# A change to a kernel

A Trainium2 kernel in Tile. Each change is traced through the code before it is run; then its result is given, and at the end why.

## The inputs

From the reference program:

~~~python
D_MODEL = 1024
BATCH = 1
SEQ = 2048
DEPTH = 1
MIX_WIDTH = D_MODEL
GLA_HEADS = 4
GLA_DK = 64
GLA_DV = 128
GLA_QK = GLA_HEADS * GLA_DK
GLA_V = GLA_HEADS * GLA_DV
GLA_GATE_RANK = 16
GLA_GATE_NORM = 16.0
HGRN_HEADS = 4
HGRN_DF = 128
HGRN_DV = 128
HGRN_F = HGRN_HEADS * HGRN_DF
HGRN_V = HGRN_HEADS * HGRN_DV
D_FF = 4 * D_MODEL
CHUNK = 64
EPS = 1e-6
IN_SPLITS = (GLA_QK, GLA_QK, GLA_V, GLA_V, GLA_GATE_RANK, HGRN_F, HGRN_F, HGRN_V, HGRN_V)
IN_COLS = sum(IN_SPLITS)
kernel_name = "hybrid_gla_hgrn2_sandwich_block"
_drawn_inputs = setup_inputs
def setup_inputs(seed: int = 0) -> dict:
    key = jax.random.key(seed)
    ks = jax.random.split(key, 16)
    f32 = jnp.float32
    def nrm(k, shape, fan_in):
        return jax.random.normal(k, shape, f32) * (fan_in ** -0.5)
    def gain(k, shape):
        return 1.0 + 0.02 * jax.random.normal(k, shape, f32)
    return {
        "x": jax.random.normal(ks[0], (BATCH, SEQ, D_MODEL), f32),
        "w_in": nrm(ks[1], (DEPTH, D_MODEL, IN_COLS), D_MODEL),
        "w_gk_up": nrm(ks[2], (DEPTH, GLA_GATE_RANK, GLA_QK), GLA_GATE_RANK),
        "b_gk": 0.02 * jax.random.normal(ks[3], (DEPTH, GLA_QK), f32),
        "gla_norm_w": gain(ks[4], (DEPTH, GLA_V)),
        "hgrn_norm_w": gain(ks[5], (DEPTH, HGRN_V)),
        "hgrn_lower_bounds": 0.01 * jax.random.normal(ks[6], (DEPTH + 1, HGRN_F), f32),
        "w_out": nrm(ks[7], (DEPTH, MIX_WIDTH, D_MODEL), MIX_WIDTH),
        "pre_mix_norm": gain(ks[8], (DEPTH, D_MODEL)),
        "post_mix_norm": gain(ks[9], (DEPTH, D_MODEL)),
        "pre_mlp_norm": gain(ks[10], (DEPTH, D_MODEL)),
        "post_mlp_norm": gain(ks[11], (DEPTH, D_MODEL)),
        "w_up": nrm(ks[12], (DEPTH, D_MODEL, D_FF), D_MODEL),
        "w_down": nrm(ks[13], (DEPTH, D_FF, D_MODEL), D_FF),
    }
def setup_inputs(seed=0):
    import zlib
    import numpy as np
    out = dict(_drawn_inputs(seed))
    spreads = {}
    factors = {'b_gk': 8.0,
     'gla_norm_w': 74.749,
     'hgrn_norm_w': 70.787,
     'hgrn_lower_bounds': 56.634,
     'post_mix_norm': 10.173,
     'pre_mlp_norm': 41.018,
     'post_mlp_norm': 58.079}
    for name, (base, spread) in spreads.items():
        noise = np.random.default_rng([zlib.crc32(name.encode()), seed]).standard_normal(out[name].shape)
        drawn = base * np.exp(spread * noise) if base else spread * noise
        out[name] = __import__('jax').numpy.asarray(drawn.astype(out[name].dtype))
    for name, factor in factors.items():
        out[name] = (out[name] * factor).astype(out[name].dtype)
    return out
~~~

## The kernel

This version passes the check below. Lines that stand in the diff are not repeated here, as marked.

~~~python
from contextlib import ExitStack
import numpy as np
import concourse.bass as bass
from concourse import mybir
F32 = mybir.dt.float32
F32R = mybir.dt.float32r
I32 = mybir.dt.int32
AF = mybir.ActivationFunctionType
ALU = mybir.AluOpType
AX = mybir.AxisListType
PSUM = bass.MemoryType.PSUM
DRAM = bass.MemoryType.DRAM
P = 128
T = 2048
D = 1024
KT = D // P
FF = 4096
# ... lines 18 to 23 stand in the diff
GLA_SCALE = 1.0 / 16.0
GQ, GK, GV, GG, GLR, HQ, HF, HI, HG = 0, 256, 512, 1024, 1536, 1552, 2064, 2576, 3088
class Layer:
    def __init__(self, tc, io, consts, exact):
# ... lines 28 to 44 stand in the diff
        return hi, lo
    def mm3(self, out, a, b, i, n):
        mm = self.nc.tensor.matmul
# ... lines 48 to 258 stand in the diff
            nc.vector.tensor_max(flag, flag, f)
            nc.vector.tensor_scalar_mul(f, r[:, 0, :], -1.0)
            nc.vector.tensor_max(flag, flag, f)
            nc.vector.tensor_copy(r[:, 1, :], mid)
            nc.scalar.activation(r, r, AF.Exp, scale=scale)
            nc.vector.tensor_scalar(g, g, LIMIT / scale, -LIMIT / scale, ALU.min, ALU.max)
            e = self.ct()
            nc.scalar.activation(e, g, AF.Exp, scale=-scale)
# ... lines 267 to 329 stand in the diff
                for h in range(2):
                    rows = slice(64 * h, 64 * h + 64)
                    nc.tensor.matmul(U[rows, cols], kT[:, j * P + 64 * h:j * P + 64 * h + 64],
                                     v[:, j, h * P:(h + 1) * P], start=True, stop=True)
            else:
                nc.tensor.matmul(U[:, cols], kT[:, cols], v[:, j, i * P:(i + 1) * P], start=True, stop=True)
        S = self.S[si]
        St = self.ct()
        for j in range(NCH):
            cols = slice(j * P, (j + 1) * P)
            dst = St[:, (j + 1) * P:(j + 2) * P] if j < NCH - 1 else S
            if self.exact:
                if j == 0:
                    nc.vector.tensor_copy(St[:, cols], S)
                nc.vector.tensor_scalar_mul(dst, St[:, cols], r[:, 0, j:j + 1])
                nc.vector.tensor_add(dst, dst, U[:, cols])
            else:
                if j == 0:
                    nc.vector.tensor_scalar_mul(St[:, cols], S, r[:, 1, 0:1])
                nc.vector.tensor_add(dst, St[:, cols], U[:, cols])
                if j < NCH - 1:
                    nc.vector.tensor_scalar(dst, dst, r[:, 0, j:j + 1], r[:, 1, j + 1:j + 2], ALU.mult, ALU.mult)
                else:
# ... lines 353 to 417 stand in the diff
                st = self.ct()
                nc.scalar.activation(st, tr, AF.Copy)
                nc.sync.dma_start(
# ... lines 421 to 513 stand in the diff
    with ExitStack() as ctx:
        ent = ctx.enter_context
        cp = ent(tc.tile_pool(name="consts", bufs=1))
        dp = ent(tc.tile_pool(name="scratch", bufs=1, space=DRAM))
        c = {}
        def load(key, shape, dt=F32):
            c[key] = cp.tile(shape, dt, name=f"c_{key}")
            nc.sync.dma_start(c[key], io[key])
        def const(key, shape, val):
# ... lines 523 to 530 stand in the diff
        const("flag_b", [P, NCH], 0.0)
        const("fmin", [P, 1], 1.0)
# ... lines 533 to 540 stand in the diff
            nc.vector.tensor_scalar(w[:, NCH:2 * NCH], c["flag_b"], LIMIT, None, ALU.is_le)
            nc.vector.tensor_scalar(w[:, 2 * NCH:], c["fmin"], 2.0 ** -60, None, ALU.is_ge)
            cnt = cp.tile([P, 1], F32, name="fl_cnt")
            nc.vector.tensor_reduce(cnt, w, AX.X, ALU.add)
            tot = fps.tile([1, 1], F32, name="fl_tot")
            nc.tensor.matmul(tot, c["ones"][:, 0:1], cnt, start=True, stop=True)
            toti = cp.tile([1, 1], I32, name="fl_int")
            nc.vector.tensor_copy(toti, tot)
            good = P * (2 * NCH + 1)
# ... lines 550 to 557 stand in the diff
    out = {}
    x = a["x"].reshape(T, D)
    out["x"] = x
    out["xT"] = np.ascontiguousarray(x.T)
    out["w_in"] = a["w_in"][0]
    out["w_gk_up"] = a["w_gk_up"][0]
    out["b_gk"] = np.ascontiguousarray(a["b_gk"].reshape(2, P).T)
    out["norm_w"] = np.ascontiguousarray(
        np.concatenate([a["gla_norm_w"][0], a["hgrn_norm_w"][0]]).reshape(8, P).T)
    out["hgrn_lower_bounds"] = np.ascontiguousarray(a["hgrn_lower_bounds"].reshape(2, 4, P).transpose(2, 1, 0))
    out["w_out"] = a["w_out"][0]
    for k in ("pre_mix_norm", "pre_mlp_norm"):
        out[k] = np.ascontiguousarray(a[k].reshape(KT, P).T)
    for k in ("post_mix_norm", "post_mlp_norm"):
        out[k] = a[k].reshape(1, D)
# ... lines 573 to 584 stand in the diff
            m = (i // (2 * h) == j // (2 * h)) & (i % (2 * h) >= h) & (j % (2 * h) < h)
        else:
            m = i == j
        lm.append(np.tile(m.astype(np.int32), (1, NCH)))
    out["lmask"] = np.stack(lm)
    return out
def kernel(**inputs):
    import concourse.bacc as _bacc
    import concourse.tile as _tile
    from concourse.bass_utils import run_bass_kernel_spmd as _run
    nc = _bacc.Bacc("TRN2", target_bir_lowering=False, num_devices=1)
    arrays, io = {}, {}
    for name, a in _layout(inputs).items():
        arrays[f"in_{name}"] = a
        io[name] = nc.dram_tensor(f"in_{name}", a.shape, mybir.dt.from_np(a.dtype), kind="ExternalInput").ap()
    io["out"] = nc.dram_tensor("out_0", (T, D), F32, kind="ExternalOutput").ap()
    with _tile.TileContext(nc) as tc:
        build(tc, io)
    r = _run(nc, [arrays], core_ids=[0])
    return r.results[0]["out_0"].reshape(1, T, D)
~~~

## The check

Each version is built for the chip and then run in the instruction-level simulator with its race detector on. The run must end, and the outputs must be finite and agree with the reference within bounds. A version can fail by a data race, a semaphore race, a deadlock, NaN or inf, wrong values, a read of memory that it has not written, or a refusal by the build. The simulator fills memory that was never written with NaN and refuses most reads of bytes that still belong to an earlier tile. Tile gives a tile its slot at its first write; tiles of one tag take their slots in the order in which the code first writes them, while other ready work may be reordered; a deadlock over slots is found when the kernel is built.

## Change 1, to the kernel above

~~~diff
--- before.py
+++ after.py
@@ -18,6 +18,10 @@
 TB = 512
 NBLK = T // TB
 NCH = TB // P
+TM = 1024
+GF = 2
+NG = FF // P // GF
+WM = 528
 EPS = 1e-6
 LIMIT = 64.0
 LEVELS = (64, 32, 16, 8, 4, 2, 1, 0)
@@ -28,17 +32,40 @@
         self.tc, self.nc, self.io, self.c, self.exact = tc, tc.nc, io, consts, exact
         self.tag = "x" if exact else "f"
         self.n = 0
+    def run(self, h1d, h2d):
+        tc = self.tc
+        with ExitStack() as ctx:
+            self.sb = ctx.enter_context(tc.tile_pool(name=f"sb{self.tag}", bufs=1))
+            self.ps = ctx.enter_context(tc.tile_pool(name=f"ps{self.tag}", bufs=1, space=PSUM))
+            self.mixer(h1d, h2d)
+            self.mlp(h1d, h2d)
     def name(self, s):
         self.n += 1
         return f"{s}_{self.tag}{self.n}"
-    def t(self, pool, shape, tag, dt=F32, bufs=None):
-        kw = {} if bufs is None else {"bufs": bufs}
-        return pool.tile(shape, dt, tag=tag, name=self.name(tag), **kw)
-    def split(self, hi, lo, raw, gain=None):
-        nc = self.nc
+    SLOTS = {"act": 32, "ws": 4, "wsr": 2, "wm": 16, "wmr": 2, "wide": 8, "ct": 14}
+    def t(self, shape, tag, dt=F32, bufs=None):
+        n = self.SLOTS[tag] if bufs is None else bufs
+        if self.exact and tag in ("ct", "wmr"):
+            n -= 1
+        return self.sb.tile(shape, dt, tag=tag, name=self.name(tag), bufs=n)
+    def ct(self):
+        return self.t([P, TB], "ct")
+    def aslot(self):
+        return self.t([P, TB], "act", F32R)
+    def zp(self):
+        return self.ps.tile([P, TB], F32, tag="zp", name=self.name("zp"), bufs=4)
+    def at(self):
+        return self.ps.tile([P, TB], F32, tag="at", name=self.name("at"), bufs=4)
+    def static(self, key, shape):
+        tl = self.sb.tile(shape, F32, name=self.name(key), bufs=1)
+        self.nc.sync.dma_start(tl, self.io[key])
+        return tl
+    def split(self, hi, lo, raw, gain=None, eng=None):
+        nc = self.nc
+        eng = nc.vector if eng is None else eng
         if gain is None:
             nc.scalar.activation(hi, raw, AF.Copy)
-            nc.vector.tensor_sub(lo, raw, hi.bitcast(F32))
+            eng.tensor_sub(lo, raw, hi.bitcast(F32))
         else:
             nc.scalar.activation(hi, raw, AF.Copy, scale=gain)
             nc.vector.scalar_tensor_tensor(lo, raw, gain, hi.bitcast(F32), ALU.mult, ALU.subtract)
@@ -48,211 +75,208 @@
         mm(out, a[0], b[0], start=i == 0, stop=False)
         mm(out, a[0], b[1], start=False, stop=False)
         mm(out, a[1], b[0], start=False, stop=i == n - 1)
-    def rstd(self, pool, ss, width, n):
-        nc = self.nc
-        ms = self.t(pool, [P, n], "ms", bufs=4)
+    def rstd(self, ss, width, n):
+        nc = self.nc
+        ms = self.t([P, n], "ms", bufs=4)
         nc.vector.tensor_scalar(ms, ss, 1.0 / width, EPS, ALU.mult, ALU.add)
-        r = self.t(pool, [P, n], "rs", bufs=4)
+        r = self.t([P, n], "rs", bufs=8)
         nc.gpsimd.tensor_tensor(r, ms, self.c["neghalf"][:, :n], ALU.pow)
         return r
-    def sigmoid(self, out, e):
-        nc = self.nc
-        nc.vector.tensor_scalar_add(e, e, 1.0)
-        nc.vector.reciprocal(out, e)
+    def sigmoid(self, out, z):
+        nc = self.nc
+        nc.scalar.activation(out, z, AF.Exp, scale=-1.0)
+        nc.scalar.activation(out, out, AF.Ln, bias=1.0)
+        nc.scalar.activation(out, out, AF.Exp, scale=-1.0)
     def mixer(self, h1d, h2d):
-        tc, nc, io, c = self.tc, self.nc, self.io, self.c
-        with ExitStack() as ctx:
-            ent = ctx.enter_context
-            self.act = ent(tc.tile_pool(name=f"act{self.tag}", bufs=1))
-            self.wp = ent(tc.tile_pool(name=f"wp{self.tag}", bufs=1))
-            self.tp = ent(tc.tile_pool(name=f"tp{self.tag}", bufs=1))
-            self.sp = ent(tc.tile_pool(name=f"sp{self.tag}", bufs=1))
-            self.ps = ent(tc.tile_pool(name=f"ps{self.tag}", bufs=1, space=PSUM))
-            self.setup_mixer()
-            hn = self.prepare(0)
-            for b in range(NBLK):
-                self.hn, self.oT = hn, []
-                for u in range(4):
-                    self.unit(u)
-                if b + 1 < NBLK:
-                    hn = self.prepare(b + 1)
-                self.out_proj(b * TB, h1d, h2d)
+        r = self.stats(0)
+        self.setup_mixer()
+        hn = self.prepare(0, r)
+        for b in range(NBLK):
+            self.hn, self.oT = hn, {}
+            for u in (0, 2, 3, 1):
+                self.unit(u)
+                if u == 3 and b + 1 < NBLK:
+                    r = self.stats(b + 1)
+            if b + 1 < NBLK:
+                hn = self.prepare(b + 1, r)
+            self.out_proj(b * TB, h1d, h2d)
     def setup_mixer(self):
-        nc, sp, io = self.nc, self.sp, self.io
-        def load(key, shape):
-            tl = sp.tile(shape, F32, name=self.name(key))
-            nc.sync.dma_start(tl, io[key])
-            return tl
-        self.pre_mix = load("pre_mix_norm", [P, KT])
-        self.normw = load("norm_w", [P, 8])
-        self.b_gk = load("b_gk", [P, 2])
-        self.wgk = load("w_gk_up", [16, 256])
-        lbr = load("hgrn_lower_bounds", [P, 4, 2])
-        self.post_mix = sp.tile([P, D], F32, name=self.name("post_mix"))
-        nc.sync.dma_start(self.post_mix, io["post_mix_norm"].broadcast_to([P, D]))
-        mx = sp.tile([P, 4], F32, name=self.name("lbm"))
+        nc, sb = self.nc, self.sb
+        self.pre_mix = self.static("pre_mix_norm", [P, KT])
+        self.normw = self.static("norm_w", [P, 8])
+        self.b_gk = self.static("b_gk", [P, 2])
+        wgk = self.t([P, TB], "ct")[:16, :256]
+        nc.sync.dma_start(wgk, self.io["w_gk_up"])
+        hi, lo = (sb.tile([16, 256], F32R, name=self.name("wgk"), bufs=1) for _ in range(2))
+        self.wgk = self.split(hi, lo, wgk)
+        lbr = self.static("hgrn_lower_bounds", [P, 4, 2])
+        self.post = self.t([P, D], "post", bufs=1)
+        nc.sync.dma_start(self.post, self.io["post_mix_norm"].broadcast_to([P, D]))
+        def small(key, shape=(P, 4)):
+            return sb.tile(list(shape), F32, name=self.name(key), bufs=1)
+        mx, e, den, self.lb, self.oml = small("lbm"), small("lbe", (P, 4, 2)), small("lbd"), small("lb"), small("oml")
         nc.vector.tensor_max(mx, lbr[:, :, 0], lbr[:, :, 1])
-        e = sp.tile([P, 4, 2], F32, name=self.name("lbe"))
         for r in range(2):
             nc.vector.tensor_sub(e[:, :, r], lbr[:, :, r], mx)
         nc.scalar.activation(e, e, AF.Exp)
-        den = sp.tile([P, 4], F32, name=self.name("lbd"))
         nc.vector.tensor_add(den, e[:, :, 0], e[:, :, 1])
         nc.vector.reciprocal(den, den)
-        self.lb = sp.tile([P, 4], F32, name=self.name("lb"))
         nc.vector.tensor_mul(self.lb, e[:, :, 0], den)
-        self.oml = sp.tile([P, 4], F32, name=self.name("oml"))
         nc.vector.tensor_scalar(self.oml, self.lb, -1.0, 1.0, ALU.mult, ALU.add)
-        self.S = []
+        self.S, self.PT, self.npt = [], [], 0
         for i in range(6):
-            s = sp.tile([P, P], F32, name=self.name("S"))
-            nc.vector.memset(s, 0.0)
-            self.S.append(s)
-        self.PT = []
+            self.S.append(small("S", (P, P)))
+            nc.vector.memset(self.S[-1], 0.0)
         for i in range(2):
-            s = sp.tile([P, TB], F32, name=self.name("PT"))
-            nc.vector.memset(s, 0.0)
-            self.PT.append(s)
-        self.npt = 0
-    def prepare(self, b):
-        nc, io, c, tp = self.nc, self.io, self.c, self.tp
-        t0 = b * TB
-        rb = self.t(self.ps, [P, TB], "zp", bufs=4)
+            self.PT.append(small("PT", (P, TB)))
+            nc.vector.memset(self.PT[-1], 0.0)
+    def stats(self, b):
+        nc = self.nc
+        out = []
         for t in range(NCH):
-            x = self.t(tp, [P, D], "wide", bufs=5)
-            nc.sync.dma_start(x, io["x"][t0 + t * P:t0 + (t + 1) * P, :])
-            ss = self.t(tp, [P, 1], "ss", bufs=6)
+            x = self.t([P, D], "wide")
+            nc.sync.dma_start(x, self.io["x"][b * TB + t * P:b * TB + (t + 1) * P, :])
+            ss = self.t([P, 1], "ss", bufs=6)
             nc.scalar.activation(x, x, AF.Square, accum_out=ss)
-            r = self.rstd(tp, ss, D, 1)
-            dg = self.t(tp, [P, P], "dg", bufs=2)
-            nc.vector.tensor_scalar_mul(dg, c["ident"], r)
+            out.append(self.rstd(ss, D, 1))
+        return out
+    def prepare(self, b, r):
+        nc, io, c = self.nc, self.io, self.c
+        rb = self.zp()
+        for t in range(NCH):
+            dg = self.t([P, P], "sq", bufs=2)
+            nc.vector.tensor_scalar_mul(dg, c["ident"], r[t])
             nc.tensor.matmul(rb[:, t * P:(t + 1) * P], c["ones"], dg, start=True, stop=True)
         hn = []
         for k in range(KT):
-            xt = self.ct()
-            nc.sync.dma_start(xt, io["xT"][k * P:(k + 1) * P, t0:t0 + TB])
+            xt = self.t([P, TB], "act") if k < 6 else self.ct()
+            nc.sync.dma_start(xt, io["xT"][k * P:(k + 1) * P, b * TB:(b + 1) * TB])
             nc.vector.scalar_tensor_tensor(xt, xt, self.pre_mix[:, k:k + 1], rb, ALU.mult, ALU.mult)
             hn.append(self.split(self.aslot(), self.aslot(), xt))
         return hn
-    def wstat(self, col, width=P):
-        nc = self.nc
-        raw = self.t(self.wp, [P, KT, P], "wsr", bufs=2)[:, :, :width]
-        nc.sync.dma_start(raw, self.io["w_in"][:, col:col + width].rearrange("(k p) n -> p k n", p=P))
-        hi, lo = (self.t(self.wp, [P, KT, P], "ws", F32R, bufs=4)[:, :, :width] for _ in range(2))
+    def wstat(self, src, col):
+        raw = self.t([P, KT, P], "wsr")
+        self.nc.sync.dma_start(raw, src[:, col:col + P].rearrange("(k p) n -> p k n", p=P))
+        hi, lo = (self.t([P, KT, P], "ws", F32R) for _ in range(2))
         return self.split(hi, lo, raw)
-    def zchan(self, col, width=P):
-        hi, lo = self.wstat(col, width)
-        ps = self.t(self.ps, [P, TB], "zp", bufs=4)[:width]
+    def zchan(self, col):
+        hi, lo = self.wstat(self.io["w_in"], col)
+        ps = self.zp()
         for k in range(KT):
             self.mm3(ps, (hi[:, k, :], lo[:, k, :]), self.hn[k], k, KT)
         return ps
-    def wmov(self, src, pieces):
-        nc = self.nc
-        out = []
-        for k in range(KT):
-            raw = self.t(self.wp, [P, 512], "wmr", bufs=1 if self.exact else 2)
-            for dst, col, n in pieces:
-                nc.sync.dma_start(raw[:, dst:dst + n], src[k * P:(k + 1) * P, col:col + n])
-            hi, lo = (self.t(self.wp, [P, 512], "wm", F32R, bufs=16) for _ in range(2))
-            out.append(self.split(hi, lo, raw))
-        return out
-    def ct(self):
-        return self.t(self.tp, [P, TB], "ct", bufs=12)
-    def aslot(self):
-        return self.t(self.act, [P, TB], "act", F32R, bufs=32)
+    def wmov(self, src, k, pieces, eng=None):
+        width = sum(n for _, n in pieces)
+        raw = self.t([P, WM], "wmr")[:, :width]
+        at = 0
+        for col, n in pieces:
+            self.nc.sync.dma_start(raw[:, at:at + n], src[k * P:(k + 1) * P, col:col + n])
+            at += n
+        hi, lo = (self.t([P, WM], "wm", F32R)[:, :width] for _ in range(2))
+        return self.split(hi, lo, raw, eng=eng)
     def unit(self, u):
-        nc, io, c, tp, exact = self.nc, self.io, self.c, self.tp, self.exact
-        gla = u < 2
-        p = u % 2
+        gla, p = u < 2, u % 2
         if u == 0:
-            gl = self.zchan(GLR, 16)
-            self.glr = self.t(tp, [16, TB], "glr", bufs=2)
-            nc.scalar.activation(self.glr, gl, AF.Copy)
-        tiles = []
-        if gla:
-            y = self.t(self.ps, [P, TB], "zp", bufs=4)
-            nc.tensor.matmul(y, self.wgk[:, p * P:(p + 1) * P], self.glr, start=True, stop=True)
-            bias = self.b_gk[:, p:p + 1]
-            e = self.ct()
-            g = self.ct()
-            nc.scalar.activation(e, y, AF.Abs, bias=bias)
-            nc.vector.tensor_scalar(g, y, bias, 0.0, ALU.add, ALU.min)
-            nc.scalar.activation(e, e, AF.Exp, scale=-1.0)
-            nc.scalar.activation(e, e, AF.Ln, bias=1.0)
-            nc.vector.tensor_sub(g, g, e)
-            qz = self.zchan(GQ + p * P)
-            q = self.ct()
-            nc.scalar.activation(q, qz, AF.Copy, scale=0.125)
-            kz = self.zchan(GK + p * P)
-            k = self.ct()
-            nc.scalar.activation(k, kz, AF.Copy)
-            tiles.append(self.decays(q, k, g, GLA_SCALE, p))
+            v, sg = self.values(u)
+            tiles = [self.gla_tile(p)]
         else:
-            for i in range(2):
-                h = 2 * p + i
-                fz = self.zchan(HF + h * P)
-                e = self.ct()
-                g = self.ct()
-                k = self.ct()
-                nc.scalar.activation(e, fz, AF.Exp, scale=-1.0)
-                self.sigmoid(e, e)
-                nc.vector.tensor_scalar(k, e, self.oml[:, h:h + 1], self.lb[:, h:h + 1], ALU.mult, ALU.add)
-                self.log_decay(g, k)
-                nc.vector.tensor_scalar(k, k, -1.0, 1.0, ALU.mult, ALU.add)
-                qz = self.zchan(HQ + h * P)
-                e = self.ct()
-                nc.scalar.activation(e, qz, AF.Exp, scale=-1.0)
-                self.sigmoid(e, e)
-                q = self.ct()
-                nc.vector.tensor_mul(q, qz, e)
-                tiles.append(self.decays(q, k, g, 1.0, 2 + h))
-        vc, gc = (GV, GG) if gla else (HI, HG)
-        w = self.wmov(io["w_in"], ((0, vc + p * 256, 256), (256, gc + p * 256, 256)))
-        v = self.t(tp, [P, NCH, 256], "vg", bufs=3)
-        sg = self.t(tp, [P, NCH, 256], "vg", bufs=3)
-        for t in range(NCH):
-            z = self.t(self.ps, [P, TB], "zp", bufs=4)
-            for kk in range(KT):
-                a = tuple(s[:, t * P:(t + 1) * P] for s in self.hn[kk])
-                self.mm3(z, a, w[kk], kk, KT)
-            nc.scalar.activation(v[:, t, :], z[:, :256], AF.Copy)
-            e = self.t(tp, [P, 256], "ge", bufs=2)
-            nc.scalar.activation(e, z[:, 256:], AF.Exp, scale=-1.0)
-            self.sigmoid(e, e)
-            nc.vector.tensor_mul(sg[:, t, :], z[:, 256:], e)
+            tiles = [self.gla_tile(p)] if gla else [self.hgrn_tile(2 * p + i) for i in range(2)]
+            v, sg = self.values(u)
         for i, tl in enumerate(tiles):
-            si = p if gla else 2 + 2 * p + i
-            St = self.states(tl, v, gla, i, si)
+            St = self.states(tl, v, gla, i, p if gla else 2 + 2 * p + i)
             for h in range(2) if gla else (i,):
                 rows = slice(64 * h, 64 * h + 64) if gla else slice(0, P)
                 self.head(u, h, rows, tl, St, v, sg)
+    def gla_tile(self, p):
+        nc, c = self.nc, self.c
+        y = self.zp()
+        self.mm3(y, tuple(w[:, p * P:(p + 1) * P] for w in self.wgk), self.glr, 0, 1)
+        bias = self.b_gk[:, p:p + 1]
+        e, g = self.ct(), self.ct()
+        nc.scalar.activation(e, y, AF.Abs, bias=bias)
+        nc.vector.tensor_scalar(g, y, bias, 0.0, ALU.add, ALU.min)
+        nc.scalar.activation(e, e, AF.Exp, scale=-1.0)
+        nc.scalar.activation(e, e, AF.Ln, bias=1.0)
+        nc.vector.tensor_sub(g, g, e)
+        q, k = self.ct(), self.ct()
+        nc.scalar.activation(q, self.zchan(GQ + p * P), AF.Copy, scale=0.125)
+        nc.scalar.activation(k, self.zchan(GK + p * P), AF.Copy)
+        return self.decays(q, k, g, GLA_SCALE)
+    def hgrn_tile(self, h):
+        nc = self.nc
+        fz = self.zchan(HF + h * P)
+        g, k = self.ct(), self.ct()
+        self.sigmoid(k, fz)
+        nc.vector.tensor_scalar(k, k, self.oml[:, h:h + 1], self.lb[:, h:h + 1], ALU.mult, ALU.add)
+        self.log_decay(g, k)
+        nc.vector.tensor_scalar(k, k, -1.0, 1.0, ALU.mult, ALU.add)
+        qz = self.zchan(HQ + h * P)
+        q = self.ct()
+        self.sigmoid(q, qz)
+        nc.vector.tensor_mul(q, qz, q)
+        return self.decays(q, k, g, 1.0)
+    def values(self, u):
+        nc, io, c = self.nc, self.io, self.c
+        gla, p = u < 2, u % 2
+        vc, gc = (GV, GG) if gla else (HI, HG)
+        pieces = [(vc + p * 256, 256), (gc + p * 256, 256)]
+        if u == 0:
+            pieces.insert(1, (GLR, 16))
+        w = [self.wmov(io["w_in"], k, pieces, nc.gpsimd) for k in range(KT)]
+        v = self.t([P, NCH, 256], "wide")
+        sg = self.t([P, NCH, 256], "wide")
+        if u == 0:
+            gt = self.at()
+        for t in range(NCH):
+            tok = slice(t * P, (t + 1) * P)
+            parts = ((0, 512),) if u else ((0, 272), (272, 528))
+            zs = []
+            for lo, hi in parts:
+                z = self.zp()[:, :hi - lo]
+                for k in range(KT):
+                    self.mm3(z, tuple(s[:, tok] for s in self.hn[k]), tuple(s[:, lo:hi] for s in w[k]), k, KT)
+                zs.append(z)
+            zv, zg = (zs[0][:, :256], zs[-1][:, -256:])
+            nc.scalar.activation(v[:, t, :], zv, AF.Copy)
+            if u == 0:
+                gl = self.t([P, 16], "gl", bufs=2)
+                nc.vector.tensor_copy(gl, zs[0][:, 256:272])
+                nc.tensor.transpose(gt[:16, tok], gl, c["ident"])
+            e = self.t([P, 256], "ge", bufs=1)
+            self.sigmoid(e, zg)
+            nc.vector.tensor_mul(sg[:, t, :], zg, e)
+        if u == 0:
+            hi, lo = (self.t([P, TB], "glr", F32R, bufs=2)[:16] for _ in range(2))
+            self.glr = self.split(hi, lo, gt[:16])
+        return v, sg
     def log_decay(self, g, f):
         nc = self.nc
         nc.scalar.activation(g, f, AF.Ln)
         if self.exact:
-            small = self.t(self.tp, [P, TB], "cti", I32, bufs=1)
+            small = self.t([P, TB], "cti", I32, bufs=1)
             nc.vector.tensor_scalar(small, f, 2.0 ** -40, None, ALU.is_lt)
             gs = self.ct()
             nc.scalar.activation(gs, f, AF.Ln, scale=2.0 ** 64)
             nc.vector.tensor_scalar_add(gs, gs, -64.0 * float(np.log(2.0)))
             nc.vector.copy_predicated(g, small, gs)
         else:
-            m = self.t(self.tp, [P, 1], "fm", bufs=4)
+            m = self.t([P, 1], "fm", bufs=4)
             nc.vector.tensor_reduce(m, f, AX.X, ALU.min)
             nc.vector.tensor_tensor(self.c["fmin"], self.c["fmin"], m, ALU.min)
-    def decays(self, q, k, g, scale, idx):
-        nc, c, tp = self.nc, self.c, self.tp
+    def decays(self, q, k, g, scale):
+        nc, c = self.nc, self.c
         b = self.ct()
-        nc.vector.tensor_tensor_scan(b, c["reset"], g, 0.0, ALU.mult, ALU.add)
+        for j in range(NCH):
+            cols = slice(j * P, (j + 1) * P)
+            nc.vector.tensor_tensor_scan(b[:, cols], c["ones"], g[:, cols], 0.0, ALU.mult, ALU.add)
         b3 = b.rearrange("p (c t) -> p c t", t=P)
-        d = g.rearrange("p (c t) -> p c t", t=P)
         last = b3[:, :, P - 1]
-        tl = {}
+        r = self.t([P, 2, NCH], "r", bufs=6)
         if not self.exact:
             mid = b3[:, :, 63]
+            d = g.rearrange("p (c t) -> p c t", t=P)
             nc.vector.tensor_sub(d, b3, b3[:, :, 63:64].broadcast_to([P, NCH, P]))
-            r = self.t(tp, [P, 2, NCH], "r", bufs=6)
-            f = self.t(tp, [P, NCH], "fl", bufs=4)
+            f = self.t([P, NCH], "fl", bufs=4)
             nc.vector.tensor_sub(r[:, 0, :], last, mid)
             flag = c["flag_a"] if scale != 1.0 else c["flag_b"]
             nc.vector.tensor_sub(f, b3[:, :, 0], mid)
@@ -267,63 +291,58 @@
             nc.vector.tensor_mul(k, k, e)
             nc.scalar.activation(g, g, AF.Exp, scale=scale)
             nc.vector.tensor_mul(q, q, g)
-            tl.update(q=q, k=k, r=r)
-        else:
-            heads = (slice(0, 64), slice(64, P)) if scale != 1.0 else (slice(0, P),)
-            pts = [self.next_pt() for _ in heads]
-            for l, h in enumerate(LEVELS):
-                mask = self.t(tp, [P, TB], "cti", I32, bufs=1)
-                nc.sync.dma_start(mask, self.io["lmask"][l])
-                if h:
-                    ql, kl = self.ct(), self.ct()
-                    bl = b.rearrange("p (n w) -> p n w", w=2 * h)
-                    nb = TB // (2 * h)
-                    q3 = ql.rearrange("p (n w) -> p n w", w=2 * h)
-                    nc.vector.tensor_sub(q3, bl, bl[:, :, h - 1:h].broadcast_to([P, nb, 2 * h]))
-                    nc.vector.tensor_scalar_max(kl, ql, 0.0)
-                    nc.vector.tensor_scalar_min(ql, ql, 0.0)
-                    nc.scalar.activation(ql, ql, AF.Exp, scale=scale)
-                    nc.scalar.activation(kl, kl, AF.Exp, scale=-scale)
-                    nc.vector.tensor_mul(ql, ql, q)
-                    nc.vector.tensor_mul(kl, kl, k)
-                else:
-                    ql, kl = q, k
-                for rows, pt in zip(heads, pts):
-                    self.scores(pt, ql, kl, rows, mask)
-            r = self.t(tp, [P, 2, NCH], "r", bufs=6)
-            nc.scalar.activation(r[:, 0, :], last, AF.Exp, scale=scale)
-            e = self.ct()
-            e3 = e.rearrange("p (c t) -> p c t", t=P)
-            nc.vector.tensor_sub(e3, b3[:, :, P - 1:P].broadcast_to([P, NCH, P]), b3)
-            nc.scalar.activation(e, e, AF.Exp, scale=scale)
-            nc.vector.tensor_mul(k, k, e)
-            nc.scalar.activation(b, b, AF.Exp, scale=scale)
-            nc.vector.tensor_mul(q, q, b)
-            tl.update(q=q, k=k, r=r, pts=pts)
-        return tl
+            return dict(q=q, k=k, r=r)
+        heads = (slice(0, 64), slice(64, P)) if scale != 1.0 else (slice(0, P),)
+        pts = [self.next_pt() for _ in heads]
+        for l, h in enumerate(LEVELS):
+            mask = self.t([P, TB], "cti", I32, bufs=1)
+            nc.sync.dma_start(mask, self.io["lmask"][l])
+            if h:
+                ql, kl = self.ct(), self.ct()
+                nb = TB // (2 * h)
+                bl, q3 = (z.rearrange("p (n w) -> p n w", w=2 * h) for z in (b, ql))
+                nc.vector.tensor_sub(q3, bl, bl[:, :, h - 1:h].broadcast_to([P, nb, 2 * h]))
+                nc.vector.tensor_scalar_max(kl, ql, 0.0)
+                nc.vector.tensor_scalar_min(ql, ql, 0.0)
+                nc.scalar.activation(ql, ql, AF.Exp, scale=scale)
+                nc.scalar.activation(kl, kl, AF.Exp, scale=-scale)
+                nc.vector.tensor_mul(ql, ql, q)
+                nc.vector.tensor_mul(kl, kl, k)
+            else:
+                ql, kl = q, k
+            for rows, pt in zip(heads, pts):
+                self.scores(pt, ql, kl, rows, mask.rearrange("p (c t) -> p c t", t=P))
+        nc.scalar.activation(r[:, 0, :], last, AF.Exp, scale=scale)
+        e = self.ct()
+        e3 = e.rearrange("p (c t) -> p c t", t=P)
+        nc.vector.tensor_sub(e3, b3[:, :, P - 1:P].broadcast_to([P, NCH, P]), b3)
+        nc.scalar.activation(e, e, AF.Exp, scale=scale)
+        nc.vector.tensor_mul(k, k, e)
+        nc.scalar.activation(b, b, AF.Exp, scale=scale)
+        nc.vector.tensor_mul(q, q, b)
+        return dict(q=q, k=k, r=r, pts=pts)
     def next_pt(self):
-        pt = self.PT[self.npt % len(self.PT)]
         self.npt += 1
-        return pt
+        return self.PT[self.npt % len(self.PT)]
     def scores(self, pt, q, k, rows, mask):
         nc = self.nc
-        sc = self.t(self.ps, [P, TB], "sc", bufs=1)
+        sc = self.at()
         for j in range(NCH):
             a, m, e = j * P, j * P + 64, (j + 1) * P
             nc.tensor.matmul(sc[0:64, a:e], k[rows, a:m], q[rows, a:e], start=True, stop=True)
             nc.tensor.matmul(sc[64:P, m:e], k[rows, m:e], q[rows, m:e], start=True, stop=True)
-        nc.vector.copy_predicated(pt[0:64], mask[0:64], sc[0:64])
-        half = [z[64:P].rearrange("p (c t) -> p c t", t=P)[:, :, 64:] for z in (pt, mask, sc)]
-        nc.vector.copy_predicated(*half)
+        pt3, sc3 = (z.rearrange("p (c t) -> p c t", t=P) for z in (pt, sc))
+        nc.vector.copy_predicated(pt3[0:64], mask[0:64], sc3[0:64])
+        nc.vector.copy_predicated(pt3[64:P, :, 64:], mask[64:P, :, 64:], sc3[64:P, :, 64:])
     def states(self, tl, v, gla, i, si):
-        nc, c, tp = self.nc, self.c, self.tp
+        nc, c = self.nc, self.c
         k, r = tl["k"], tl["r"]
-        tr = self.t(self.ps, [P, TB], "tr", bufs=1)
+        tr = self.at()
         for j in range(NCH):
             nc.tensor.transpose(tr[:, j * P:(j + 1) * P], k[:, j * P:(j + 1) * P], c["ident"])
         kT = self.ct()
         nc.scalar.activation(kT, tr, AF.Copy)
-        U = self.t(self.ps, [P, TB], "u", bufs=1)
+        U = self.at()
         for j in range(NCH):
             cols = slice(j * P, (j + 1) * P)
             if gla:
@@ -353,65 +372,66 @@
                     nc.vector.tensor_scalar_mul(dst, dst, r[:, 0, j:j + 1])
         return St
     def head(self, u, h, rows, tl, St, v, sg):
-        nc, c, tp = self.nc, self.c, self.tp
+        nc, c = self.nc, self.c
         q, k = tl["q"], tl["k"]
         if self.exact:
             pt = tl["pts"][h if len(tl["pts"]) > 1 else 0]
         else:
             pt = self.next_pt()
-            self.scores(pt, q, k, rows, c["cmask"])
-        o = self.t(self.ps, [P, TB], "o", bufs=1)
+            self.scores(pt, q, k, rows, c["cmask"].unsqueeze(1).broadcast_to([P, NCH, P]))
+        o = self.at()
         hc = slice(h * P, (h + 1) * P)
-        ss = self.t(tp, [P, NCH], "ss4", bufs=4)
+        ss = self.t([P, NCH], "ss4", bufs=4)
         for j in range(NCH):
             cols = slice(j * P, (j + 1) * P)
             nc.tensor.matmul(o[:, cols], pt[:, cols], v[:, j, hc], start=True, stop=False)
             nc.tensor.matmul(o[:, cols], q[rows, cols], St[rows, cols], start=False, stop=True)
-        sq = self.t(tp, [P, P], "sq", bufs=2)
+        sq = self.t([P, P], "sq", bufs=2)
         for j in range(NCH):
             nc.scalar.activation(sq, o[:, j * P:(j + 1) * P], AF.Square, accum_out=ss[:, j:j + 1])
-        rs = self.rstd(tp, ss, P, NCH)
+        rs = self.rstd(ss, P, NCH)
         og = self.ct()
         for j in range(NCH):
             cols = slice(j * P, (j + 1) * P)
             nc.vector.scalar_tensor_tensor(og[:, cols], o[:, cols], rs[:, j:j + 1], sg[:, j, hc],
                                            ALU.mult, ALU.mult)
-        tr = self.t(self.ps, [P, TB], "tr", bufs=1)
+        tr = self.at()
         for j in range(NCH):
             nc.tensor.transpose(tr[:, j * P:(j + 1) * P], og[:, j * P:(j + 1) * P], c["ident"])
-        self.oT.append(self.split(self.aslot(), self.aslot(), tr, self.normw[:, 2 * u + h:2 * u + h + 1]))
+        n = 2 * u + h
+        self.oT[n] = self.split(self.aslot(), self.aslot(), tr, self.normw[:, n:n + 1])
     def out_proj(self, t0, h1d, h2d):
-        nc, io, c, tp = self.nc, self.io, self.c, self.tp
-        mix = [self.t(tp, [P, D], "wide", bufs=5) for _ in range(NCH)]
-        ss = [self.t(tp, [P, 2], "ssm", bufs=8) for _ in range(NCH)]
+        nc, io, c = self.nc, self.io, self.c
+        mix = [self.t([P, D], "wide") for _ in range(NCH)]
+        ss = [self.t([P, 2], "ssm", bufs=8) for _ in range(NCH)]
         for half in range(2):
             hc = slice(half * 512, half * 512 + 512)
-            w = self.wmov(io["w_out"], ((0, half * 512, 512),))
+            order = list(self.oT)
+            w = [self.wmov(io["w_out"], k, ((half * 512, 512),), nc.gpsimd) for k in order]
             for t in range(NCH):
-                z = self.t(self.ps, [P, TB], "zp", bufs=4)
-                for k in range(KT):
-                    a = tuple(s[:, t * P:(t + 1) * P] for s in self.oT[k])
-                    self.mm3(z, a, w[k], k, KT)
+                z = self.zp()
+                for i, k in enumerate(order):
+                    self.mm3(z, tuple(s[:, t * P:(t + 1) * P] for s in self.oT[k]), w[i], i, KT)
                 nc.scalar.activation(mix[t][:, hc], z, AF.Copy)
                 junk = self.ct()
                 nc.scalar.activation(junk, z, AF.Square, accum_out=ss[t][:, half:half + 1])
         for t in range(NCH):
             tok = slice(t0 + t * P, t0 + (t + 1) * P)
-            tot = self.t(tp, [P, 1], "ss", bufs=6)
+            tot = self.t([P, 1], "ss", bufs=6)
             nc.vector.tensor_add(tot, ss[t][:, 0:1], ss[t][:, 1:2])
-            r = self.rstd(tp, tot, D, 1)
+            r = self.rstd(tot, D, 1)
             h1 = mix[t]
-            x = self.t(tp, [P, D], "wide", bufs=5)
+            x = self.t([P, D], "wide")
             nc.sync.dma_start(x, io["x"][tok, :])
-            nc.vector.scalar_tensor_tensor(h1, h1, r, self.post_mix, ALU.mult, ALU.mult)
+            nc.vector.scalar_tensor_tensor(h1, h1, r, self.post, ALU.mult, ALU.mult)
             nc.vector.tensor_add(h1, h1, x)
             nc.sync.dma_start(h1d[tok, :], h1)
-            tot = self.t(tp, [P, 1], "ss", bufs=6)
+            tot = self.t([P, 1], "ss", bufs=6)
             nc.scalar.activation(x, h1, AF.Square, accum_out=tot)
-            r = self.rstd(tp, tot, D, 1)
+            r = self.rstd(tot, D, 1)
             nc.vector.tensor_scalar_mul(x, h1, r)
             for hh in range(2):
-                tr = self.t(self.ps, [P, TB], "tr", bufs=1)
+                tr = self.at()
                 for j in range(4):
                     kk = hh * 4 + j
                     nc.tensor.transpose(tr[:, j * P:(j + 1) * P], x[:, kk * P:(kk + 1) * P], c["ident"])
@@ -421,93 +441,78 @@
                     h2d[hh * 512:hh * 512 + 512, tok].rearrange("(k p) t -> p k t", p=P),
                     st.rearrange("p (k t) -> p k t", t=P))
     def mlp(self, h1d, h2d):
-        tc, nc, io, c = self.tc, self.nc, self.io, self.c
-        TM = 1024
-        NS = TM // 512
-        NT = TM // P
-        GF = 2
-        NG = FF // P // GF
-        with ExitStack() as ctx:
-            ent = ctx.enter_context
-            mp = ent(tc.tile_pool(name=f"mp{self.tag}", bufs=1))
-            ps = ent(tc.tile_pool(name=f"mps{self.tag}", bufs=1, space=PSUM))
-            gain = mp.tile([P, KT], F32, name=self.name("pre_mlp"))
-            nc.sync.dma_start(gain, io["pre_mlp_norm"])
-            post = mp.tile([P, D], F32, name=self.name("post_mlp"))
-            nc.sync.dma_start(post, io["post_mlp_norm"].broadcast_to([P, D]))
-            def load_h2(s):
-                t0 = s * TM
-                out = []
-                for k in range(KT):
-                    row = []
-                    for m in range(NS):
-                        raw = self.t(mp, [P, 512], "tmp", bufs=6)
-                        nc.sync.dma_start(raw, h2d[k * P:(k + 1) * P, t0 + m * 512:t0 + (m + 1) * 512])
-                        hi = self.t(mp, [P, 512], "h2", F32R, bufs=2 * KT * NS)
-                        lo = self.t(mp, [P, 512], "h2", F32R, bufs=2 * KT * NS)
-                        row.append(self.split(hi, lo, raw, gain[:, k:k + 1]))
-                    out.append(row)
-                return out
-            def up(h2, g):
-                out = []
-                for f in range(g * GF, g * GF + GF):
-                    raw = self.t(mp, [P, KT, P], "wur", bufs=2)
-                    nc.sync.dma_start(raw, io["w_up"][:, f * P:(f + 1) * P].rearrange("(k p) n -> p k n", p=P))
-                    whi, wlo = (self.t(mp, [P, KT, P], "wu", F32R, bufs=4) for _ in range(2))
-                    self.split(whi, wlo, raw)
-                    row = []
-                    for m in range(NS):
-                        z = self.t(ps, [P, 512], "up", bufs=3)
-                        for k in range(KT):
-                            self.mm3(z, (whi[:, k, :], wlo[:, k, :]), h2[k][m], k, KT)
-                        r = self.t(mp, [P, 512], "tmp", bufs=6)
-                        nc.scalar.activation(r, z, AF.Relu)
-                        hi, lo = (self.t(mp, [P, 512], "u2", F32R, bufs=4 * GF * NS) for _ in range(2))
-                        nc.vector.tensor_mul(r, r, r)
-                        row.append(self.split(hi, lo, r))
-                    out.append(row)
-                return out
-            def down(acc, u2, g):
-                w = []
-                for f in range(g * GF, g * GF + GF):
-                    raw = self.t(mp, [P, D], "wdr", bufs=2)
-                    nc.sync.dma_start(raw, io["w_down"][f * P:(f + 1) * P, :])
-                    hi, lo = (self.t(mp, [P, D], "wd", F32R, bufs=6) for _ in range(2))
-                    w.append(self.split(hi, lo, raw))
-                for t in range(NT):
-                    for half in range(2):
-                        hc = slice(half * 512, half * 512 + 512)
-                        z = self.t(ps, [P, 512], "dn", bufs=5)
-                        for i in range(GF):
-                            m, tt = divmod(t, 4)
-                            a = tuple(s[:, tt * P:(tt + 1) * P] for s in u2[i][m])
-                            self.mm3(z, a, tuple(s[:, hc] for s in w[i]), i, GF)
-                        if g == 0:
-                            nc.scalar.activation(acc[t][:, hc], z, AF.Copy)
-                        else:
-                            nc.vector.tensor_add(acc[t][:, hc], acc[t][:, hc], z)
-            for s in range(T // TM):
-                h2 = load_h2(s)
-                acc = [self.t(mp, [P, D], "acc", bufs=NT) for _ in range(NT)]
-                prev = None
-                for g in range(NG):
-                    u2 = up(h2, g)
-                    if prev is not None:
-                        down(acc, prev, g - 1)
-                    prev = u2
-                down(acc, prev, NG - 1)
-                for t in range(NT):
-                    tok = slice(s * TM + t * P, s * TM + (t + 1) * P)
-                    a = acc[t]
-                    h1 = self.t(mp, [P, D], "wdr", bufs=2)
-                    nc.sync.dma_start(h1, h1d[tok, :])
-                    junk = self.t(mp, [P, D], "wdr", bufs=2)
-                    tot = self.t(mp, [P, 1], "ss", bufs=4)
-                    nc.scalar.activation(junk, a, AF.Square, accum_out=tot)
-                    r = self.rstd(mp, tot, D, 1)
-                    nc.vector.scalar_tensor_tensor(a, a, r, post, ALU.mult, ALU.mult)
-                    nc.vector.tensor_add(h1, h1, a)
-                    nc.sync.dma_start(io["out"][tok, :], h1)
+        nc, io = self.nc, self.io
+        self.pre_mlp = self.static("pre_mlp_norm", [P, KT])
+        self.post = self.t([P, D], "post", bufs=1)
+        nc.sync.dma_start(self.post, io["post_mlp_norm"].broadcast_to([P, D]))
+        for s in range(T // TM):
+            h2 = self.load_h2(s, h2d)
+            acc = [self.t([P, D], "wide") for _ in range(TM // P)]
+            u2 = [self.up(h2, f) for f in range(GF)]
+            for g in range(NG):
+                nxt = []
+                w = [self.wdown(f) for f in range(g * GF, (g + 1) * GF)]
+                for m in range(TM // 512):
+                    if g + 1 < NG:
+                        nxt.append(self.up(h2, (g + 1) * GF + m))
+                    self.down(acc, u2, w, g, m)
+                u2 = nxt
+            for t in range(TM // P):
+                self.finish(s * TM + t * P, acc[t], h1d)
+    def load_h2(self, s, h2d):
+        out = [[None] * (TM // 512) for _ in range(KT)]
+        for m in range(TM // 512):
+            for k in range(KT):
+                t0 = s * TM + m * 512
+                raw = self.t([P, TB], "glr", bufs=2)
+                self.nc.sync.dma_start(raw, h2d[k * P:(k + 1) * P, t0:t0 + 512])
+                out[k][m] = self.split(self.aslot(), self.aslot(), raw, self.pre_mlp[:, k:k + 1])
+        return out
+    def up(self, h2, f):
+        nc = self.nc
+        hi, lo = self.wstat(self.io["w_up"], f * P)
+        row = []
+        for m in range(TM // 512):
+            z = self.zp()
+            for k in range(KT):
+                self.mm3(z, (hi[:, k, :], lo[:, k, :]), h2[k][m], k, KT)
+            r = self.ct()
+            nc.scalar.activation(r, z, AF.Relu)
+            uh, ul = (self.t([P, TB], "ct", F32R) for _ in range(2))
+            nc.vector.tensor_mul(r, r, r)
+            row.append(self.split(uh, ul, r))
+        return row
+    def wdown(self, f):
+        return [self.wmov(self.io["w_down"], f, ((half * 512, 512),)) for half in range(2)]
+    def down(self, acc, u2, w, g, m):
+        nc = self.nc
+        for tt in range(4):
+            t = 4 * m + tt
+            for half in range(2):
+                hc = slice(half * 512, half * 512 + 512)
+                z = self.at()
+                for i in range(GF):
+                    self.mm3(z, tuple(s[:, tt * P:(tt + 1) * P] for s in u2[i][m]), w[i][half], i, GF)
+                if g == 0:
+                    nc.scalar.activation(acc[t][:, hc], z, AF.Copy)
+                else:
+                    nc.vector.tensor_add(acc[t][:, hc], acc[t][:, hc], z)
+    def finish(self, t0, a, h1d):
+        nc = self.nc
+        ss = self.t([P, 2], "ssm", bufs=8)
+        for half in range(2):
+            junk = self.t([P, 512], "glr", bufs=2)
+            nc.scalar.activation(junk, a[:, half * 512:half * 512 + 512], AF.Square, accum_out=ss[:, half:half + 1])
+        tot = self.t([P, 1], "ss", bufs=6)
+        nc.vector.tensor_add(tot, ss[:, 0:1], ss[:, 1:2])
+        r = self.rstd(tot, D, 1)
+        for half in range(2):
+            hc = slice(half * 512, half * 512 + 512)
+            h1 = self.t([P, 512], "glr", bufs=2)
+            nc.sync.dma_start(h1, h1d[t0:t0 + P, hc])
+            nc.vector.scalar_tensor_tensor(a[:, hc], a[:, hc], r, self.post[:, hc], ALU.mult, ALU.mult)
+            nc.vector.tensor_add(a[:, hc], a[:, hc], h1)
+        nc.sync.dma_start(self.io["out"][t0:t0 + P, :], a)
 def build(tc, io, force=False):
     nc = tc.nc
     nc.scalar.preload_act_table_set("natural_log_exp_and_others")
@@ -523,8 +528,7 @@
             c[key] = cp.tile(shape, F32, name=f"c_{key}")
             nc.vector.memset(c[key], val)
         load("ident", [P, P])
-        load("reset", [P, TB])
-        load("cmask", [P, TB], I32)
+        load("cmask", [P, P], I32)
         const("ones", [P, P], 1.0)
         const("neghalf", [P, NCH], -0.5)
         const("flag_a", [P, NCH], 0.0)
@@ -533,8 +537,7 @@
         h1d = dp.tile([T, D], F32, name="h1_scratch")
         h2d = dp.tile([D, T], F32, name="h2_scratch")
         fast = Layer(tc, io, c, False)
-        fast.mixer(h1d, h2d)
-        fast.mlp(h1d, h2d)
+        fast.run(h1d, h2d)
         with tc.tile_pool(name="flagps", bufs=1, space=PSUM) as fps:
             w = cp.tile([P, 2 * NCH + 1], F32, name="fl_ok")
             nc.vector.tensor_scalar(w[:, :NCH], c["flag_a"], LIMIT / GLA_SCALE, None, ALU.is_le)
@@ -550,8 +553,7 @@
             ok = nc.values_load(toti[0:1, 0:1], min_val=0, max_val=good)
         with tc.If(ok < (good + 1 if force else good)):
             slow = Layer(tc, io, c, True)
-            slow.mixer(h1d, h2d)
-            slow.mlp(h1d, h2d)
+            slow.run(h1d, h2d)
 _OUT = "out"
 def _layout(inp):
     a = {k: np.ascontiguousarray(v) for k, v in inp.items()}
@@ -573,12 +575,9 @@
     out["w_up"] = a["w_up"][0]
     out["w_down"] = a["w_down"][0]
     out["ident"] = np.eye(P, dtype=np.float32)
-    reset = np.ones((P, TB), np.float32)
-    reset[:, ::P] = 0.0
-    out["reset"] = reset
     j = np.arange(P)[:, None]
     i = np.arange(P)[None, :]
-    out["cmask"] = np.tile((j <= i).astype(np.int32), (1, NCH))
+    out["cmask"] = (j <= i).astype(np.int32)
     lm = []
     for h in LEVELS:
         if h:
~~~

### Trace

1. The hunks, in order.
   - Constants `TM`, `GF`, `NG` move to module level, and `WM = 528` is new.
   - `run` opens one SBUF and one PSUM pool per layer. `SLOTS` sets act 32, ws 4, wsr 2, wm 16, wmr 2, wide 8, ct 14, less one ct and one wmr when exact. PSUM tags become `zp` 4 and `at` 4. `split` gains `eng`.
   - `rstd` gives `rs` 8 slots. `sigmoid` becomes Exp, Ln, Exp.
   - The mixer runs units 0, 2, 3, 1, with `stats(b + 1)` after unit 3. `prepare` takes six `xt` from `act` and two from `ct`.
   - `values` adds the 16 gate columns to unit 0's weights and transposes them into `gt`. `wmov` is per row block.
   - `decays` scans per chunk against `ones`. `scores` takes a 3-D mask. `oT` becomes a dict.
   - `mlp` interleaves `up` and `down` in `ct`, `at`, `wm`, `glr` and `wide`.
   - `build` drops `reset` and shrinks `cmask` to [P, P].

2. SBUF space, bytes per partition in the fast layer: act 65536, ws 16384, wsr 8192, wm 16 × 2112 = 33792, wmr 4224, wide 32768, ct 28672. These come to 189568. Adding glr 4096, post 4096, ge 1024, sq 1024, S 3072, PT 4096 and wgk 2048 gives 209024.
   Small tags at 32 B each: ms 4, rs 8, ss 6, r 6, fl 4, fm 4, ss4 4, ssm 8, so 44 × 32 = 1408. `gl` is 128, and the ten small static tiles are 320. The layer is 210880. Constants are 3 × 512 + 4 × 32, then fl_ok 64, cnt 32, int 32: 1792. The total is 212672.
   The Trainium skill's SBUF page gives 224 − 16 = 208 KiB usable, approximately, which is 212992. The sum fits with at most 320 bytes left, too little to exclude a small hidden reserve. The exact layer loses 2048, 2112 and the 256 of fl and fm, and gains cti 2048, so it is smaller.

3. PSUM: each `zp` and `at` tile is 2048 B, one bank. 4 + 4 = 8 banks, exactly the memory. `flagps` opens after `fast.run` has closed its `ExitStack`. This closes.

4. `act` slots. Does the extra `xt` use overfill 32? In `prepare(0)`, k = 5 has 10 live halves, one `xt` and two new halves: 13. At the end 16 are live. The eight heads add 16 `oT` tiles, so 32 are held. `prepare(b + 1)` stands after unit 1, the last reader of the old `hn`, so 16 slots are free and its peak is 13, then 16. The next block's first `oT` follows `out_proj(b)`. Closed, since slots come from a free pool rather than by fixed rotation.

5. `wide` and `rs`. After unit 3, at most v and sg plus four `x` tiles are live, 6 of 8. `out_proj` holds four `mix` and transient `x`. The four `rs` tiles of `stats(b + 1)` live across unit 1, whose two heads take two more: 6 of 8. The four `ss` tiles are released by `rstd`. Closed.

6. Unit 0's values. `pieces.insert(1, (GLR, 16))` gives columns 0–255 for v, 256–271 for the gate rank, 272–527 for the gate. The DMAs fill all 528 columns of `raw`, and `parts` (0, 272), (272, 528) keep each matmul within one bank. `zs[0][:, :256]` is v. `zs[-1][:, -256:]` is the whole second tile for u = 0 and columns 256–511 of a 512-wide tile otherwise. It relies on a negative start in a slice, which follows NumPy-like indexing.
   The split on `nc.gpsimd` touches only `raw`, `hi`, `lo`, all in SBUF, so the rule that GpSimd cannot reach PSUM is kept. The `gt[:16]` split uses the default `nc.vector`, which may read PSUM with its one PSUM input.

7. Is `glr` read where not written? The transposes write `gt[:16, tok]` for all four `tok`. `split` writes `[:16]` of both halves, and `mm3` in `gla_tile` reads 16 rows. Unit 0 calls `values` before `gla_tile`. Unit 1 reads the same pair later in the block, and two slots suffice because the next pair follows. `mm3(..., 0, 1)` starts on its first matmul and stops on its third. Closed.

8. `sigmoid`: exp(−ln(1 + exp(−z))) is the logistic function. The projections are of normalised rows with weights of variance 1/1024, so z is of order one and exp(−z) is far from overflow. `out` is written before its in-place reads. In `hgrn_tile` no `e` tile is left behind from the old reciprocal form.

9. `decays`. The old scan multiplied by 0 at each chunk start; four scans from 0.0 with `ones` give the same sums. `ones` is [P, 128], matching `cols`. `r` is allocated earlier, yet its first write is unchanged in meaning. For GLA in `exact`, two `next_pt` calls still return two distinct tiles; incrementing first merely swaps their order.

10. `scores`. The mask is `cmask.unsqueeze(1).broadcast_to([P, NCH, P])`, step 0 over the chunks, and the same mask served each chunk in the tiled version. `sc` rows 0–63 are written for all columns, and rows 64–127 only for m:e. The second copy reads `sc3[64:P, :, 64:]`, exactly those. Untouched `PT` entries are the memset zeros. Closed.

11. `out_proj`. `order` is 0, 1, 4, 5, 6, 7, 2, 3. `w[i]` loads rows of `order[i]` and `oT[k]` is the same k, so the contraction pairs correctly; `n = 2 * u + h` also picks the right gain. Sixteen `wm` tiles per half fit, and half 1 waits on half 0's earlier matmuls.

12. The MLP's `ct` count is the sharpest slot question. The initial `u2` holds 2 × 2 × 2 = 8. `up` for m = 0: the first row peaks at 8 + 3 = 11 and leaves 10; the second peaks at 13 and leaves 12. `down(…, 0)` reads `u2[0][0]` and `u2[1][0]`, freeing 4, so 8 remain. `up` for m = 1 again peaks at 13 and leaves 12; `down(…, 1)` frees 4, leaving 8 for the next g.
   A middle trip, g = 7, repeats this, and g = 15 has no `up`. The fast layer has 14 slots and the exact layer has 14 − 1 = 13, which just suffices. Every awaited release is from code earlier than the waiting write.

13. Other MLP tags: `wdown` takes 8 `wm` tiles per g, so two groups fit. `load_h2` takes 8 × 2 × 2 = 32 `act` tiles; its second pass follows all `up` calls of the first. Eight `acc` tiles fill `wide`, each first written for g = 0 by the ScalarE copy. `nxt` covers f = 2(g + 1) + m, that is 2 through 31, with 0 and 1 done first. `post` has one slot, and its second write follows the mixer's last read.
    In `finish`, both halves of `ss` are written before the add, and each `glr` tile is released before a third is needed. `h1d` and `h2d` remain Tile DRAM tiles, so their write-to-read order is tracked.

14. No fault follows from the printed lines. The riskiest places are the SBUF margin of at most 320 bytes and the exact layer's 13 `ct` slots. The second is closed by `self.down(acc, u2, w, g, m)` standing inside the m loop, which frees four tiles before the next `up`. The first closes by the sum, with the chance of a build refusal as the main residue; the negative slice adds a little. The forecast is a pass.

Verdict before the run: it passes the check (chance of passing: 80 in 100).

### Result

The version passed the check.

## Why change 1 passed

A near version deadlocked:

~~~text
DeadlockException: Deadlock detected!
Tile ws_f2155_10410 (needed by I-10412, InstActivation from kernel.py::67) is waiting for a slot of tag 'ws' of pool 'sbf' (bufs=4); all of that tag's slots are held by ws_f2121_10246, ws_f2122_10247, ws_f2132_10316, ws_f2133_10317.
Tile wsr_f2204_10700 (needed by I-10701, InstDMACopy from kernel.py::159) is waiting for a slot of tag 'wsr' of pool 'sbf' (bufs=2); all of that tag's slots are held by wsr_f2154_10408, wsr_f2173_10542.
Tile wmr_f2248_10980 (needed by I-10981, InstDMACopy from kernel.py::173) is waiting for a slot of tag 'wmr' of pool 'sbf' (bufs=2); all of that tag's slots are held by wmr_f2242_10968, wmr_f2245_10974.
[cut]
~~~

From that version to this one:

~~~diff
--- before.py
+++ after.py
@@ -150,5 +150,5 @@
         hn = []
         for k in range(KT):
-            xt = self.t([P, TB], "act")
+            xt = self.t([P, TB], "act") if k < 6 else self.ct()
             nc.sync.dma_start(xt, io["xT"][k * P:(k + 1) * P, b * TB:(b + 1) * TB])
             nc.vector.scalar_tensor_tensor(xt, xt, self.pre_mix[:, k:k + 1], rb, ALU.mult, ALU.mult)
@@ -465,5 +465,5 @@
             for k in range(KT):
                 t0 = s * TM + m * 512
-                raw = self.t([P, 512], "act")
+                raw = self.t([P, TB], "glr", bufs=2)
                 self.nc.sync.dma_start(raw, h2d[k * P:(k + 1) * P, t0:t0 + 512])
                 out[k][m] = self.split(self.aslot(), self.aslot(), raw, self.pre_mlp[:, k:k + 1])
~~~

The tightest place is `load_h2`. It returns 8 × 2 × 2 = 32 halves, and `"act": 32` gives exactly 32 slots, which stay held until the last `up` call of the pass has read them. What keeps this right is `raw = self.t([P, TB], "glr", bufs=2)`: the staging tile takes no `act` slot.

The near version wrote `raw = self.t([P, 512], "act")`. At the last pair (m = 1, k = 7) 30 halves are held, `raw` is the 31st and `hi` the 32nd. `lo` needs a 33rd. Its first write is the `scalar_tensor_tensor` in `split`, which also reads `raw`, so `raw` cannot be released first. Every `up` call of the pass needs that pair. The first hunk is not this fault: with `xt` in `act`, `prepare(b + 1)` would also want a 33rd slot at k = 7, but `out_proj(b)` does not need that tile and frees the `oT` slots, and the holders in the message are tiles of the MLP.

The message shows the queue behind it. One `up` uses 3 + 2 × 4 = 11 names, the distance from ws_f2121 to ws_f2132, so the four `ws` holders are f = 0 and 1. After them come 12 `wdown` names, then wsr_f2154, whose split needs ws_f2155. wsr_f2173 and wsr_f2204 fit later `up` calls; wmr_f2242 starts the weights of g = 2. The `act` line itself is likely in the cut part.

The rule comes from the code's counts and the message: a tile cannot wait for a slot whose holder is released only by that tile's own first write.

On a chip. No chip run of this version is shown, and a pass in the simulator leaves that open.

The trace in hindsight. The forecast was right. Step 13 decided it most nearly: "`load_h2` takes 8 × 2 × 2 = 32 `act` tiles" is the exact fill. It did not say that `raw` lies in `glr`, the fact that keeps the 33rd tile away, and step 14 ranked other places as riskiest. On recount the SBUF total is 212672 with less than 320 bytes left, the mixer's `act` use ends at 32, and the MLP's `ct` peak is 13. The result settles the build doubts: the SBUF margin and the slice `zs[-1][:, -256:]` are accepted. Step 2's allowance for a hidden reserve was a guess. Whether the `exact` layer executes on these inputs is not shown, so its values are not run as far as the print shows.

To carry over. When a loader's results fill a tag exactly, check that its staging tile uses another tag: count held results, the staging tile and both new halves at the last trip.
